# A change to a kernel

A Trainium2 kernel in raw Bass. Each change is traced through the code before it is run; then its result is given, and at the end why.

## The inputs

From the reference program:

~~~python
D_MODEL = 1024
BATCH = 1
SEQ = 256
DEPTH = 2
CHUNK = 64
Q_BLOCK = 128
D_FF = 2816
EPS = 1e-6
MLA_HEADS = 8
MLA_NOPE = 64
MLA_ROPE = 32
MLA_QK = MLA_NOPE + MLA_ROPE
MLA_V = 64
Q_LORA = 256
KV_LORA = 128
ROPE_BASE = 10000.0
RWKV_HEADS = 8
RWKV_HEAD = 64
RWKV_W = RWKV_HEADS * RWKV_HEAD
DECAY_LORA = 64
A_LORA = 64
GATE_LORA = 160
GN_EPS = 64e-5
MLA_W = MLA_HEADS * MLA_V
MIX_W = MLA_W + RWKV_W
MLA_IN = Q_LORA + KV_LORA + MLA_ROPE
RWKV_SIZES = (RWKV_W, DECAY_LORA, RWKV_W, RWKV_W, A_LORA, GATE_LORA)
RWKV_IN = sum(RWKV_SIZES)
N_IN = MLA_IN + RWKV_IN
kernel_name = 'hybrid_mla_rwkv7_macaron_encoder'
f32 = jnp.float32
_drawn_inputs = setup_inputs
def setup_inputs(seed: int = 0) -> dict:
    key = jax.random.key(seed)
    ks = jax.random.split(key, 40)
    cnt = [0]
    L = DEPTH
    def nxt():
        kk = ks[cnt[0]]
        cnt[0] += 1
        return kk
    def nrm(shape, scale):
        return jax.random.normal(nxt(), shape, jnp.float32) * scale
    def gain(shape):
        return 1.0 + nrm(shape, 0.05)
    def unif(shape, lo, hi):
        return jax.random.uniform(nxt(), shape, jnp.float32, lo, hi)
    return {
        'x': nrm((BATCH, SEQ, D_MODEL), 1.0),
        'ffn1_norm': gain((L, D_MODEL)),
        'ffn1_w_gate': nrm((L, D_MODEL, D_FF), D_MODEL ** -0.5),
        'ffn1_w_up': nrm((L, D_MODEL, D_FF), D_MODEL ** -0.5),
        'ffn1_w_down': nrm((L, D_FF, D_MODEL), D_FF ** -0.5),
        'mix_norm': gain((L, D_MODEL)),
        'w_in': nrm((L, D_MODEL, N_IN), D_MODEL ** -0.5),
        'q_lat_norm': gain((L, Q_LORA)),
        'w_q_up': nrm((L, Q_LORA, MLA_HEADS * MLA_QK), Q_LORA ** -0.5),
        'kv_lat_norm': gain((L, KV_LORA)),
        'w_kv_up': nrm((L, KV_LORA, MLA_HEADS * (MLA_NOPE + MLA_V)), KV_LORA ** -0.5),
        'q_norm': gain((L, MLA_QK)),
        'k_norm': gain((L, MLA_QK)),
        'shift_mu': unif((L, RWKV_IN), 0.0, 1.0),
        'w0': unif((L, RWKV_W), -4.0, 0.0),
        'w2': nrm((L, DECAY_LORA, RWKV_W), 0.5 * DECAY_LORA ** -0.5),
        'a0': nrm((L, RWKV_W), 0.1),
        'a2': nrm((L, A_LORA, RWKV_W), A_LORA ** -0.5),
        'g2': nrm((L, GATE_LORA, RWKV_W), GATE_LORA ** -0.5),
        'k_k': 0.85 + nrm((L, RWKV_W), 0.05),
        'k_a': gain((L, RWKV_W)),
        'r_k': nrm((L, RWKV_HEADS, RWKV_HEAD), 0.1),
        'gn_gain': gain((L, RWKV_W)),
        'gn_bias': nrm((L, RWKV_W), 0.02),
        'out_norm_mla': gain((L, MLA_W)),
        'out_norm_rwkv': gain((L, RWKV_W)),
        'w_out': nrm((L, MIX_W, D_MODEL), MIX_W ** -0.5),
        'ffn2_norm': gain((L, D_MODEL)),
        'ffn2_w_gate': nrm((L, D_MODEL, D_FF), D_MODEL ** -0.5),
        'ffn2_w_up': nrm((L, D_MODEL, D_FF), D_MODEL ** -0.5),
        'ffn2_w_down': nrm((L, D_FF, D_MODEL), D_FF ** -0.5),
    }
def setup_inputs(seed=0):
    import zlib
    import numpy as np
    out = dict(_drawn_inputs(seed))
    spreads = {}
    factors = {'k_k': 2.86, 'gn_bias': 3.239, 'ffn2_norm': 2.701}
    for name, (base, spread) in spreads.items():
        noise = np.random.default_rng([zlib.crc32(name.encode()), seed]).standard_normal(out[name].shape)
        drawn = base * np.exp(spread * noise) if base else spread * noise
        out[name] = __import__('jax').numpy.asarray(drawn.astype(out[name].dtype))
    for name, factor in factors.items():
        out[name] = (out[name] * factor).astype(out[name].dtype)
    return out
~~~

## The kernel

This version passes the check below. Parts that the changes do not touch are left out, as marked.

~~~python
from contextlib import ExitStack
import numpy as np
import concourse.bass as bass
from concourse import mybir
F32 = mybir.dt.float32
F32R = mybir.dt.float32r
BF16 = mybir.dt.bfloat16
I32 = mybir.dt.int32
ALU = mybir.AluOpType
ACT = mybir.ActivationFunctionType
AX_X = mybir.AxisListType.X
P = 128
SEQ, D, DEPTH, F = 256, 1024, 2, 2816
DT, FT = D // P, F // P
H, NOPE, ROPE, DV = 8, 64, 32, 64
QK = NOPE + ROPE
QL, KVL = 256, 128
RW, HEAD, C = 512, 64, 64
NC = SEQ // C
HP = RW // P
G = NC * HP
# ... lines 22 to 29 left out
EPS, GN_EPS = 1e-6, 64e-5
DECAY = float(np.exp(-0.5))
SCALE = float(QK) ** -0.5
# ... lines 33 to 44 left out
ROW = {}
# ... lines 46 to 64 left out
    row, col = (i % C)[:, None], np.arange(C)[None, :]
# ... lines 66 to 87 left out
        self.sem, self.names, self.n = sem, names, 0
        assert len(set(names)) == len(names)
    def at(self, rnd, name):
        return rnd * len(self.names) + (self.names.index(name) + 1)
    def step(self, name):
        assert self.names[self.n % len(self.names)] == name, (name, self.names[self.n % len(self.names)])
        self.n += 1
        return 1
# ... lines 96 to 127 left out
LO, UP = slice(0, 64), slice(64, 128)
def newton(prefix):
    return [f"{prefix}_{s}" for s in ("shift", "seed") + tuple(f"{x}{i}" for i in range(3) for x in ("sq", "err", "y"))]
# ... lines 131 to 137 stand in the diff
    return [f"mask{p}", f"max{p}", f"nmax{p}"]
def pair(name):
# ... lines 140 to 174 stand in the diff
    with ExitStack() as ctx:
# ... lines 176 to 179 left out
        bank = [ctx.enter_context(nc.psum_tensor(f"bank{i}", [P, 512], F32)) for i in range(8)]
# ... lines 181 to 189 left out
        xhi = sb("xhi", [P, DT, SEQ], F32R)
        xlo = sb("xlo", [P, DT, SEQ], F32R)
# ... lines 192 to 196 left out
        root = sb("root", [P, 3, 32])
        R = sb("R", [P, SEQ])
        scaled = sb("scaled", [P, 2, SEQ])
        ymr = sb("ymr", [P, 2])
        zeros = sb("zeros", [P, 512], BF16)
        E = sb("E", [P, G, C + 1])
        stat = sb("stat", [P, 256])
# ... lines 204 to 219 left out
        rT, kT, vT, zl, ta, lc, kk, sc, einv, kmod, gT, bonus = (unit(i) for i in range(12))
        w2a2 = unit(10)[:, 0:RW]
        kf = unit(10)
# ... lines 223 to 226 left out
        b_tok, k_tok, v_tok = (tokens[:, i] for i in range(3))
        tC, pC, uC = stacks(6), stacks(7), stacks(1)
        rec = unit(3).rearrange("p (s h i) -> p s h i", s=4, h=HP)
        yT, yN, ysc = unit(6), unit(5), unit(14)
        lat = unit(14)[:, 0:768].rearrange("p (t n) -> p t n", t=3)
        lat_sq = unit(15)[:, 0:768].rearrange("p (t n) -> p t n", t=3)
        qk = soft[:].rearrange("p (s g d) -> p s g d", s=2, g=2 * H)
# ... lines 234 to 242 left out
        ymla = unit(9).rearrange("p (t n) -> p t n", t=2)
        rqs = stat[:, 40:56]
        xlat = [sb(f"xlat{i}", [P, 3, SEQ], F32R) for i in range(2)]
        scrap2 = unit(1)
# ... lines 247 to 249 left out
        def con(name):
            lo, hi = CONST[name]
            return cst[:, lo:hi]
        ident = con("ident")
        def col(name, i=0):
            return prm[:, ROW[name] + i:ROW[name] + i + 1]
# ... lines 256 to 270 left out
        mix_dve, mix_act, mix_pe = Steps(sem("mix_dve"), MIX_V), Steps(sem("mix_act"),
                                                                       MIX_A), Steps(sem("mix_pe"), MIX_P)
# ... lines 273 to 386 left out
        def _(act):
# ... lines 388 to 431 left out
            def mixing(l):
                def ahead(i):
                    name = MIX_BLOCKS[i]
                    split(mix_block(l, name), block_width(name),
                          (half_in[name], 16 * (l + 1)) if name in half_in else None)
                def mu(t):
                    i = RW_TILES.index(t) % 2
                    act.wait_ge(mix_dve.sem, mix_dve.at(l, f"pr_{t}"))
                    nc.scalar.activation(shift[:, i, 1:SEQ + 1], scaled[:, i, :], ACT.Copy,
                                         scale=col(*mu_col(t))).then_inc(mix_act.sem, mix_act.step(f"mu_{t}"))
# ... lines 442 to 480 left out
                act.wait_ge(mix_dve.sem, mix_dve.at(l, "lat_n"))
# ... lines 482 to 492 left out
                nc.scalar.activation(zl, zl, ACT.Identity, bias=half[:, 16:17],
                                     scale=-DECAY / 2).then_inc(mix_act.sem, mix_act.step("lw"))
                act.wait_ge(mix_dve.sem, mix_dve.at(l, "sh_k3"))
                for j in range(4):
                    ins = nc.scalar.activation(sc[:, SEQ * j:SEQ * (j + 1)], kT[:, SEQ * j:SEQ * (j + 1)], ACT.Square,
                                               scale=col("k_k", j))
                ins.then_inc(mix_act.sem, mix_act.step("kksq"))
# ... lines 500 to 507 left out
                ins.then_inc(mix_act.sem, mix_act.step("kv_e"))
                ahead(13), mu("r0")
                act.wait_ge(mix_act.sem, mix_act.at(l, "kv_e"))
# ... lines 511 to 520 left out
                act.wait_ge(mix_dve.sem, mix_dve.at(l, "lc"))
                lc_g = lc.rearrange("p (g i) -> p g i", g=G)
                nc.scalar.activation(E[:, :, 1:C + 1], lc_g, ACT.Exp).then_inc(mix_act.sem, mix_act.step("E"))
                nc.scalar.activation(einv, lc, ACT.Exp, scale=-1.0).then_inc(mix_act.sem, mix_act.step("einv"))
# ... lines 525 to 533 stand in the diff
                    ins = nc.scalar.activation(kf[:, SEQ * j:SEQ * (j + 1)], ta[:, SEQ * j:SEQ * (j + 1)], ACT.Identity,
                                               bias=half[:, 8 + j:9 + j], scale=half[:, 12 + j:13 + j])
                ins.then_inc(mix_act.sem, mix_act.step("kf"))
# ... lines 537 to 546 left out
                act.wait_ge(mix_dve.sem, mix_dve.at(l, "sh_g0"))
                nc.scalar.activation(lora[:, 1, :], lora[:, 1, :], ACT.Tanh, scale=0.5)
                nc.scalar.activation(lora[64:96, 2, :], lora[64:96, 2, :], ACT.Tanh,
                                     scale=0.5).then_inc(mix_act.sem, mix_act.step("gs0"))
# ... lines 551 to 556 left out
                def kept_tokens(name, dst):
                    for b in range(2):
                        act.wait_ge(mix_pe.sem, mix_pe.at(l, f"{name}_{b}"))
                        nc.scalar.activation(dst[:, 8 * b:8 * b + 8, :], bank[6 + b][:].rearrange("p (g i) -> p g i", g=8),
                                             ACT.Copy).then_inc(mix_act.sem, mix_act.step(f"{name}_{b}"))
                def kept_qk(m):
                    hq, s = m // 2, m % 2
                    for t in range(2):
                        act.wait_ge(mix_pe.sem, mix_pe.at(l, f"Q{m}_{t}"))
# ... lines 566 to 572 stand in the diff
                kept_p(2)
                kept_p(3)
                act.wait_ge(mix_dve.sem, mix_dve.at(l, "k_c"))
# ... lines 576 to 596 left out
                act.wait_ge(mix_dve.sem, mix_dve.at(l, "yc"))
                nc.scalar.activation(ysc, yT, ACT.Square).then_inc(mix_act.sem, mix_act.step("gsq"))
                kept_prob(3)
                kept_prob(4)
                kept_prob(5)
# ... lines 602 to 614 stand in the diff
                for j in range(HP):
                    nc.scalar.activation(xhi[:, 4 + j, :], yN[:, SEQ * j:SEQ * (j + 1)], ACT.Copy,
                                         scale=col("out_norm_rwkv", j)).then_inc(mix_act.sem, mix_act.step(f"yhi{4 + j}"))
                nc.scalar.activation(ysc, yN, ACT.Square).then_inc(mix_act.sem, mix_act.step("rsq"))
# ... lines 619 to 626 left out
        def _(dve):
# ... lines 628 to 634 left out
            def rsqrt(st, rnd, prefix, n, dst=None):
                v, y, t = (root[:, i, 0:n] for i in range(3))
                def did(name, ins):
                    ins.then_inc(st.sem, st.step(f"{prefix}_{name}"))
                    dve.wait_ge(st.sem, st.at(rnd, f"{prefix}_{name}"))
                did("shift", V_.tensor_scalar(t.bitcast(I32), v.bitcast(I32), 1, None, ALU.logical_shift_right))
                did("seed",
                    V_.tensor_scalar(y.bitcast(I32), t.bitcast(I32), -1.0, float(0x5F3759DF), ALU.mult,
                                     ALU.add))
                for i in range(3):
                    did(f"sq{i}", V_.tensor_tensor(t, y, y, ALU.mult))
                    did(f"err{i}", V_.scalar_tensor_tensor(t, t, -0.5, v, ALU.mult, ALU.mult))
                    did(f"y{i}", V_.scalar_tensor_tensor(dst if dst is not None and i == 2 else y, t, 1.5, y,
                                                         ALU.add, ALU.mult))
# ... lines 649 to 736 left out
            def mixing(l):
                def ahead(i):
                    split(mix_block(l, MIX_BLOCKS[i]), block_width(MIX_BLOCKS[i]))
                def tiles(v, j):
                    return v[:, SEQ * j:SEQ * (j + 1)]
# ... lines 742 to 745 left out
                def eight(v, b):
                    return v[:, 8 * b:8 * b + 8, :]
                def bank8(i):
                    return bank[i][:].rearrange("p (g i) -> p g i", g=8)
# ... lines 750 to 758 left out
                def scale(t):
                    i = RW_TILES.index(t)
                    if i >= 2:
                        dve.wait_ge(mix_dve.sem, mix_dve.at(l, f"sh_{RW_TILES[i - 2]}"))
                    dve.wait_ge(w_used, mixed(l, t))
                    V_.tensor_tensor(scaled[:, i % 2, :], bank[MIX_TILES.index(t) % 4][:, 0:SEQ], R[:],
                                     ALU.mult).then_inc(mix_dve.sem, mix_dve.step(f"pr_{t}"))
                def mixed_with_last(t):
                    i = RW_TILES.index(t)
                    dve.wait_ge(mix_act.sem, mix_act.at(l, f"mu_{t}"))
                    m = ROW[mu_col(t)[0]] + mu_col(t)[1] - ROW["mu_r"]
                    V_.scalar_tensor_tensor(dest[t], scaled[:, i % 2, :], omm[:, m:m + 1],
                                            shift[:, i % 2, 0:SEQ], ALU.mult, ALU.add).then_inc(mix_dve.sem, mix_dve.step(f"sh_{t}"))
# ... lines 772 to 807 left out
                ins.then_inc(mix_dve.sem, mix_dve.step("lat_n"))
# ... lines 809 to 813 left out
                kg, kr, km, km2 = (v.rearrange("p (t d) -> p t d", t=2) for v in (kpe_g, kpe_r, kpe_m, kpe_m2))
                V_.tensor_tensor(kg, kpe[:], qkgain[:, 1:2, :].to_broadcast((P, 2, ROPE)),
                                 ALU.mult).then_inc(mix_dve.sem, mix_dve.step("kg"))
                dve.wait_ge(mix_dve.sem, mix_dve.at(l, "kg"))
# ... lines 818 to 822 left out
                                 ALU.mult).then_inc(mix_dve.sem, mix_dve.step("kr_m"))
                dve.wait_ge(mix_dve.sem, mix_dve.at(l, "kr_m"))
                V_.tensor_tensor(kr[:, :, lo_half], km[:, :, lo_half], km2[:, :, lo_half], ALU.subtract)
                V_.tensor_tensor(kr[:, :, hi_half], km[:, :, hi_half], km2[:, :, hi_half],
                                 ALU.add).then_inc(mix_dve.sem, mix_dve.step("kr"))
                dve.wait_ge(mix_act.sem, mix_act.at(l, "lat_hi"))
# ... lines 829 to 839 stand in the diff
                    kv = bank[4 + j][:].rearrange("p (h d) -> p h d", h=4)
                    h0 = H * t + 4 * hf
# ... lines 842 to 848 stand in the diff
                dve.wait_ge(mix_dve.sem, mix_dve.at(l, "kkms"))
                rsqrt(mix_dve, l, "kk", 16)
                V_.tensor_copy(sc.rearrange("p (g i) -> p g i", g=16),
                               root[:, 1, 0:16].unsqueeze(2).to_broadcast((P, 16, 64))).then_inc(mix_dve.sem, mix_dve.step("kkw"))
# ... lines 853 to 855 left out
                for j in range(4):
                    ins = V_.scalar_tensor_tensor(tiles(kk, j), tiles(kT, j), col("k_k", j),
                                                  bank[4 + j // 2][:, SEQ * (j % 2):SEQ * (j % 2 + 1)], ALU.mult, ALU.mult)
                ins.then_inc(mix_dve.sem, mix_dve.step("kk"))
# ... lines 860 to 867 stand in the diff
                        ins = fn(c)
                    return ins
                per_chunk(lambda c: V_.scalar_tensor_tensor(grouped(AR[:, :, 0, :])[:, c], chunked(kk)[:, c],
                                                            -1.0, E_c[:, c, :, 0:C], ALU.mult,
                                                            ALU.mult)).then_inc(mix_dve.sem, mix_dve.step("a_c"))
                dve.wait_ge(mix_dve.sem, mix_dve.at(l, "kk2"))
# ... lines 874 to 884 stand in the diff
                                     ALU.mult).then_inc(mix_dve.sem, mix_dve.step(f"p1a{b}"))
                for b in range(2):
# ... lines 887 to 912 stand in the diff
                    for b in range(2):
                        dve.wait_ge(mix_pe.sem, mix_pe.at(l, f"u{k}_{b}"))
                        V_.tensor_tensor(eight(uC, b), bank8(4 + b), lev,
# ... lines 916 to 919 left out
                def kept_gram(name):
                    for b in range(2):
                        c = b + (2 if name == "gl" else 0)
                        dve.wait_ge(mix_pe.sem, mix_pe.at(l, f"{name}_{b}"))
                        V_.tensor_tensor(M2[:, 4 * c:4 * c + 4],
                                         bank[6 + b][:].rearrange("p (g s i) -> p g s i", g=4, s=2),
# ... lines 926 to 934 stand in the diff
# ... lines 935 to 942 left out
                dve.wait_ge(mix_dve.sem, mix_dve.at(l, "rqs"))
# ... lines 944 to 973 left out
                dve.wait_ge(mix_dve.sem, mix_dve.at(l, "k_c"))
# ... lines 975 to 978 left out
                dve.wait_ge(mix_act.sem, mix_act.at(l, "gs0"))
                V_.tensor_scalar(lora[:, 1, :], lora[:, 1, :], 0.5, 0.5, ALU.mult,
                                 ALU.add).then_inc(mix_dve.sem, mix_dve.step("gs0"))
# ... lines 982 to 1020 left out
                dve.wait_ge(mix_dve.sem, mix_dve.at(l, "ye1"))
                dve.wait_ge(mix_pe.sem, mix_pe.at(l, "mean"))
                for b in range(2):
                    s = slice(512 * b, 512 * (b + 1))
                    ins = V_.tensor_tensor(yT[:, s], yT[:, s], bank[4 + b][:], ALU.subtract)
# ... lines 1026 to 1031 stand in the diff
                dve.wait_ge(mix_dve.sem, mix_dve.at(l, "gv"))
# ... lines 1033 to 1059 stand in the diff
                    ins = V_.tensor_scalar(tiles(yN, j).rearrange("p (c i) -> p c i", c=NC), y_h[:, j],
                                           col("gn_gain", j), col("gn_bias", j), ALU.mult, ALU.add)
                ins.then_inc(mix_dve.sem, mix_dve.step("gg"))
                ahead(out0 + 3)
                dve.wait_ge(mix_dve.sem, mix_dve.at(l, "gg"))
                dve.wait_ge(mix_dve.sem, mix_dve.at(l, "bonus1"))
                V_.tensor_tensor(yN, yN, bonus, ALU.add).then_inc(mix_dve.sem, mix_dve.step("gb"))
                dve.wait_ge(mix_dve.sem, mix_dve.at(l, "gb"))
# ... lines 1068 to 1094 stand in the diff
                dve.wait_ge(mix_pe.sem, mix_pe.at(l, "prm1"))
# ... lines 1096 to 1103 left out
        def _(pe):
# ... lines 1105 to 1109 left out
            def turn(out, in_):
                n = in_.shape[0]
                return nc.tensor.transpose(out, in_, ident[0:n, 0:n])
# ... lines 1113 to 1139 left out
            def keep_clock(b, n):
                for _ in range(n):
                    mm(bank[b][:], zeros[:, 0:P], zeros[:], start=True, stop=True)
# ... lines 1143 to 1191 left out
            def mixing(l):
# ... lines 1193 to 1238 left out
                tile("k2")
                pe.wait_ge(small_in, l * SMALL_IN + SMALL_IN)
                pe.wait_ge(mix_act.sem, mix_act.at(l, "tanh_w"))
                pe.wait_ge(mix_dve.sem, mix_dve.at(l, "lat_n"))
# ... lines 1243 to 1250 left out
                tile("k3")
                b = blk("kvup")
                pe.wait_ge(mix_dve.sem, mix_dve.at(l, "lat_lo"))
# ... lines 1254 to 1262 left out
                tile("r0")
                pe.wait_ge(mix_act.sem, mix_act.at(l, "kv_e"))
                pe.wait_ge(mix_dve.sem, mix_dve.at(l, "kv_e"))
# ... lines 1266 to 1272 left out
                        pe.wait_ge(mix_dve.sem, mix_dve.at(l, "kkms"))
# ... lines 1274 to 1280 left out
                tile("r1")
                pe.wait_ge(mix_dve.sem, mix_dve.at(l, "kkw"))
                pe.wait_ge(mix_act.sem, mix_act.at(l, "qe1"))
                spread_heads(4).then_inc(mix_pe.sem, mix_pe.step("kkb"))
                tile("r2"), tile("r3"), tile("v0")
                pe.wait_ge(mix_dve.sem, mix_dve.at(l, "b_c"))
# ... lines 1287 to 1291 left out
                tile("v1"), tile("v2"), tile("v3")
# ... lines 1293 to 1298 left out
                tile("g0")
                eyes = con("eyes")
                for b in range(2):
                    pe.wait_ge(mix_dve.sem, mix_dve.at(l, ("pr_v3", "pr_g0")[b]))
                    for j in range(8):
                        ins = both(bank[b][:, 64 * j:64 * (j + 1)], pC[:, 8 * b + j, :], eyes, j == 0, False,
# ... lines 1305 to 1311 stand in the diff
                    for b in range(2):
                        if name in before:
                            st, what = before[name]
                            pe.wait_ge(st.sem, st.at(l, f"{what}_{b}"))
                        out = bank[6 + b]
                        if name == "br":
                            pe.wait_ge(mix_dve.sem, mix_dve.at(l, "r_c"))
                            for j in range(8):
                                ins = both(out[:, 64 * j:64 * (j + 1)], bC[:, 8 * b + j, :], AR[:, 8 * b + j, 1, :],
                                           True, True)
                        if name in ("gk", "gl"):
                            c = b + (2 if name == "gl" else 0)
                            pe.wait_ge(mix_dve.sem, mix_dve.at(l, "k_c"))
                            for h in range(HP):
                                ins = both(out[:, P * h:P * (h + 1)], kC[:, 4 * c + h, :],
                                           AR[:, 4 * c + h].rearrange("p s i -> p (s i)"), True, True)
                        if name in ("tb", "tk", "tv"):
                            if name == "tk":
                                pe.wait_ge(mix_dve.sem, mix_dve.at(l, "k_c"))
                            if name == "tv":
                                pe.wait_ge(mix_dve.sem, mix_dve.at(l, "sh_v3"))
                            for j in range(8):
                                g = 8 * b + j
                                src = {"tb": bC[:, g, :], "tk": kC[:, g, :], "tv": vT_g[:, g // HP, g % HP, :]}[name]
                                ins = both(out[:, 64 * j:64 * (j + 1)], src, eyes, True, True)
                        if name[0] == "Q":
                            hq, s = int(name[1]) // 2, int(name[1]) % 2
                            pe.wait_ge(mix_dve.sem, mix_dve.at(l, "qr"))
# ... lines 1340 to 1346 stand in the diff
                        if k == 1:
                            pe.wait_ge(mix_dve.sem, mix_dve.at(l, "p1_1"))
                        for j in range(8):
                            g = 8 * b + j
# ... lines 1351 to 1356 stand in the diff
                        pe.wait_ge(mix_dve.sem, mix_dve.at(l, f"um{k}_{b}"))
# ... lines 1358 to 1372 left out
                        pe.wait_ge(mix_act.sem, mix_act.at(l, "gT0"))
# ... lines 1374 to 1383 left out
                        pe.wait_ge(mix_act.sem, mix_act.at(l, "gT1"))
# ... lines 1385 to 1430 left out
                def turned_prob(i):
                    b, m = i // 3, i % 3
                    if i == 1:
                        pe.wait_ge(mix_dve.sem, mix_dve.at(l, "bonus0"))
# ... lines 1435 to 1442 stand in the diff
                def attended(h):
                    b, j = h // 4, h % 4
                    if j == 0:
# ... lines 1446 to 1460 stand in the diff
                    ins = mm(bank[4 + b][:], con("meanbd"), yT[:, 512 * b:512 * (b + 1)], start=True, stop=True)
                ins.then_inc(mix_pe.sem, mix_pe.step("mean"))
# ... lines 1463 to 1468 stand in the diff
                for j in range(8):
# ... lines 1470 to 1490 stand in the diff
                                    wlo[:, b.slot, s], k % 4 == 0, k % 4 == 3, skip_group_check=True)
# ... lines 1492 to 1498 left out
                pe.wait_ge(mix_dve.sem, mix_dve.at(l, "gy"))
# ... lines 1500 to 1506 left out
                ins.then_inc(mix_pe.sem, mix_pe.step("rms"))
# ... lines 1508 to 1542 left out
~~~

## The check

Each version is built for the chip and then run in the instruction-level simulator with its race detector on. The run must end, and the outputs must be finite and agree with the reference within bounds. A version can fail by a data race, a semaphore race, a deadlock, NaN or inf, wrong values, a read of memory that it has not written, or a refusal by the build. The simulator fills memory that was never written with NaN and refuses most reads of bytes that still belong to an earlier tile.

## Change 1, to the kernel above

~~~diff
--- before.py
+++ after.py
@@ -131,7 +131,7 @@
 NORM_V = [f"lo{i}" for i in range(4)] + ["ms"] + newton("norm") + ["row"]
 NORM_A = [f"hi{i}" for i in range(4)] + ["sq"]
 LV = range(1, LEVELS + 1)
-FILLS = {0: ("tb",), 1: ("tv", "br"), 2: ("tk", "gk"), 3: ("gl",), 4: ("Q0", "Q1"), 5: ("Q2", "Q3")}
+FILLS = {1: ("tv", "br"), 2: ("tk", "gk"), 3: ("gl",), 4: ("Q0", "Q1"), 5: ("Q2", "Q3")}
 def tile_steps(t, *more):
     return [f"pr_{t}", f"sh_{t}"] + list(more)
 def max_steps(p):
@@ -140,35 +140,34 @@
     return [f"{name}_{b}" for b in range(2)]
 MIX_V = (["prm1", "prm", "omm", "half_wa", "one_k", "half_k", "qkcol"] + NORM_V
          + ["pr_q0", "pr_q1", "pr_kv"] + tile_steps("gp") + tile_steps("wa", "lat_ms", *newton("lat")) + tile_steps("k0")
-         + tile_steps("k1", "lat_n") + tile_steps("k2", "kg", "kr_m", "kr", "lat_lo") + tile_steps("k3", "lc", "kv_e")
-         + tile_steps("r0", "kkms", *newton("kk"), "kkw") + tile_steps("r1", "kk", "kk2") + tile_steps("r2", "a_c", "b_c")
-         + tile_steps("r3") + tile_steps("v0", "kmod") + tile_steps("v1", "p1a0", "p1a1", "p1_0", "p1_1")
-         + tile_steps("v2", "kss", "qkms", *newton("qk"), "rqs") + tile_steps("v3", "r_c") + tile_steps("g0")
-         + ["t0_0", "t0_1"]
-         + pair("um1") + pair("tb") + ["k_c", "tc1_0"] + pair("br") + ["tc1_1"]
+         + tile_steps("k1", "lat_n") + tile_steps("k2", "kg", "kr_m", "kr", "lat_lo") + tile_steps("k3", "kv_e")
+         + tile_steps("r0", "lc", "kkms", *newton("kk"), "kkw") + tile_steps("r1", "kk", "kk2", "a_c", "b_c") + tile_steps("r2")
+         + tile_steps("r3") + tile_steps("v0", "p1a0", "p1a1", "p1_0", "p1_1") + tile_steps("v1")
+         + tile_steps("v2", "kmod") + tile_steps("v3", "r_c") + ["pr_g0", "t0_0", "t0_1", "sh_g0"]
+         + pair("um1") + ["kss", "qkms"] + newton("qk") + ["rqs", "k_c", "tc1_0"] + pair("br") + ["tc1_1"]
          + pair("um2") + ["kn", "kx", "tc2_0"] + pair("gk") + ["tc2_1", "qg"]
          + pair("um3") + pair("gl") + ["qr_m"] + pair("tc3") + ["qr"]
          + pair("um4") + ["rk", "gs0", "gs1"] + pair("tc4") + pair("um5")
          + ["x0", "u0", "s0"] + max_steps(0) + ["x1", "u1", "sa1", "s1"] + max_steps(1)
          + ["ye0", "x2", "bonus0", "bonus1", "u2"] + max_steps(2) + ["sa2", "s2", "x3", "u3"] + max_steps(3)
-         + ["ye1", "pT1", "pT2", "yc", "rinv", "gv"] + newton("gv") + ["gvw", "o", "ylo0", "ylo1", "gy", "gg", "gb", "gm", "yms"] + newton("ym")
-         + [f"ylo{4 + j}" for j in range(HP)]
+         + ["ye1", "pT1", "pT2", "yc", "rinv", "o0", "gv"] + newton("gv") + ["gvw", "o1", "ylo0", "ylo1", "gy", "ylo2", "ylo3", "gg", "gb", "gm"]
+         + [f"ylo{4 + j}" for j in range(HP)] + ["yss", "yms"] + newton("ym")
          + [f"resm{i}" for i in range(4)] + ["rms"] + newton("rms"))
 MIX_A = (NORM_A + ["lat_sq", "mu_gp", "mu_wa", "tanh_w", "mu_k0", "mu_k1", "kpe", "kpsq", "mu_k2", "lat_hi", "tz", "ta",
-                   "mu_k3", "lw", "kksq", "kv_e", "mu_r0", "ksq0", "qe0", "qe1", "E", "einv", "mu_r1", "ksq", "mu_r2",
-                   "qsq0", "mu_r3", "kf", "mu_v0", "m1_0", "m1_1", "qsq", "mu_v1", "mu_v2", "mu_v3", "mu_g0", "gs0"]
-         + pair("tv") + pair("pc1") + pair("tk") + pair("pc2") + pair("pc3")
+                   "mu_k3", "lw", "kksq", "kv_e", "mu_r0", "ksq0", "qe0", "qe1", "E", "einv", "mu_r1", "ksq", "qsq0",
+                   "mu_r2", "mu_r3", "kf", "mu_v0", "m1_0", "m1_1", "qsq", "mu_v1", "mu_v2", "mu_v3", "mu_g0", "gs0"]
+         + pair("tb") + pair("tv") + pair("pc1") + pair("tk") + pair("pc2") + pair("pc3")
          + pair("Q0") + pair("Q1") + pair("pc4") + pair("Q2") + pair("Q3") + pair("pc5")
-         + ["gT0", "ex0", "gT1", "ex1", "ex2", "pT0", "ex3", "gsq", "pT3", "pT4", "pT5", "yhi0", "yhi1", "ysq"]
+         + ["gT0", "ex0", "gT1", "ex1", "ex2", "pT0", "ex3", "gsq", "pT3", "pT4", "pT5", "yhi0", "yhi1", "ysq0", "yhi2", "yhi3", "ysq"]
          + [f"yhi{4 + j}" for j in range(HP)] + ["rsq"])
 MIX_P = (["prm1", "prm", "rb", "latss", "latb", "peT", "z", "a", "kkss", "kkb", "gb0", "gb1", "tp0", "tp1", "ti0", "ti1"]
-         + pair("tb")
          + [x for k in LV for x in [f"u{k}_0", f"u{k}_1"]
+            + (pair("tb") if k == 1 else [])
             + [y for b in range(2) for y in (pair(FILLS[k][b]) if b < len(FILLS[k]) else [])
                + ([f"t{k}_{b}"] if k < LEVELS else []) + [f"p{k}_{b}"]]]
          + ["x0", "sc0", "u0", "gup_0", "s0", "y0", "gup_1", "x1", "sc1", "u1", "s1", "y1", "bsum_0", "bsum_1", "x2", "u2", "sc2",
-            "s2", "y2", "x3", "u3", "sc3", "y3", "pT0", "pT1", "pT2", "mean", "pT3", "pT4", "pT5", "var", "pv",
-            "gvb", "yT0", "yT1", "rms", "sum0", "sum1", "sum2"])
+            "s2", "y2", "x3", "u3", "sc3", "y3", "pT0", "pT1", "pT2", "mean", "pv0", "pT3", "pT4", "pT5", "var",
+            "yT0", "pv1", "gvb", "yT1", "rms", "sum0", "sum1", "sum2"])
 def mu_col(tile):
     return {"wa": ("mu_wa", 0), "g0": ("mu_g", 0), "gp": ("mu_g2", 0)}.get(tile) or (f"mu_{tile[0]}", int(tile[1]))
 def build(nc, x, par, w, consts, out):
@@ -525,9 +524,10 @@
                 ahead(16), mu("r1")
                 act.wait_ge(mix_dve.sem, mix_dve.at(l, "kv_e"))
                 squares("ksq", 1, H, 2 * H, True)
-                ahead(17), mu("r2")
+                ahead(17)
                 act.wait_ge(mix_act.sem, mix_act.at(l, "qe1"))
                 squares("qsq0", 0, 0, H, True)
+                mu("r2")
                 ahead(18), mu("r3")
                 act.wait_ge(mix_act.sem, mix_act.at(l, "ta"))
                 for j in range(4):
@@ -566,7 +566,8 @@
                         nc.scalar.activation(qkT[s][hq][0:QK, :, P * t:P * (t + 1)],
                                              bank[6 + t][0:QK, :].rearrange("p (h n) -> p h n", h=4), ACT.Copy,
                                              scale=qkcol[0:QK, s:s + 1]).then_inc(mix_act.sem, mix_act.step(f"Q{m}_{t}"))
-                act.wait_ge(mix_dve.sem, mix_dve.at(l, "rqs"))
+                act.wait_ge(mix_act.sem, mix_act.at(l, "qsq"))
+                kept_tokens("tb", b_tok)
                 kept_tokens("tv", v_tok)
                 kept_p(1)
                 kept_tokens("tk", k_tok)
@@ -602,13 +603,13 @@
                 for i in range(2):
                     act.wait_ge(mix_pe.sem, mix_pe.at(l, f"yT{i}"))
                     for f in (2 * i, 2 * i + 1):
-                        ins = nc.scalar.activation(xhi[:, f, :], bank[2 + i][:, SEQ * (f % 2):SEQ * (f % 2 + 1)],
-                                                   ACT.Copy, scale=col("out_norm_mla", f))
-                    ins.then_inc(mix_act.sem, mix_act.step(f"yhi{i}"))
-                for t in range(2):
-                    ins = nc.scalar.activation(scrap2[:, 512 * t:512 * (t + 1)], ymla[:, t, :], ACT.Square,
-                                               accum_out=stat[:, 160 + t:161 + t])
-                ins.then_inc(mix_act.sem, mix_act.step("ysq"))
+                        nc.scalar.activation(xhi[:, f, :], bank[6 if i else 2][:, SEQ * (f % 2):SEQ * (f % 2 + 1)],
+                                             ACT.Copy, scale=col("out_norm_mla", f)).then_inc(mix_act.sem, mix_act.step(f"yhi{f}"))
+                    for t in range(2):
+                        ins = nc.scalar.activation(scrap2[:, 512 * t + SEQ * i:512 * t + SEQ * (i + 1)],
+                                                   ymla[:, t, SEQ * i:SEQ * (i + 1)], ACT.Square,
+                                                   accum_out=stat[:, 160 + 2 * i + t:161 + 2 * i + t])
+                    ins.then_inc(mix_act.sem, mix_act.step("ysq" if i else "ysq0"))
                 out0 = MIX_BLOCKS.index("out0")
                 ahead(out0 + 3), ahead(out0 + 4), ahead(out0 + 5)
                 act.wait_ge(mix_dve.sem, mix_dve.at(l, "gm"))
@@ -829,11 +830,6 @@
                 V_.tensor_tensor(xlat[1][:], lat, xlat[0][:].bitcast(F32),
                                  ALU.subtract).then_inc(mix_dve.sem, mix_dve.step("lat_lo"))
                 scale("k3"), ahead(11), mixed_with_last("k3")
-                dve.wait_ge(mix_act.sem, mix_act.at(l, "lw"))
-                for j in range(4):
-                    ins = V_.tensor_tensor_scan(tiles(lc, j), con("reset"), tiles(zl, j), 0.0, ALU.mult, ALU.add)
-                ins.then_inc(mix_dve.sem, mix_dve.step("lc"))
-                ahead(12)
                 dve.wait_ge(w_used, mixed(l, "kvup"))
                 for j in (2, 3):
                     t, hf = j // 2, j % 2
@@ -842,7 +838,12 @@
                     V_.tensor_copy(qk[:, 1, h0:h0 + 4, 0:NOPE], kv[:, :, 0:NOPE])
                     ins = V_.tensor_copy(V[:, t, 4 * hf:4 * hf + 4, :], kv[:, :, NOPE:])
                 ins.then_inc(mix_dve.sem, mix_dve.step("kv_e"))
+                ahead(12)
                 scale("r0"), ahead(13), mixed_with_last("r0")
+                dve.wait_ge(mix_act.sem, mix_act.at(l, "lw"))
+                for j in range(4):
+                    ins = V_.tensor_tensor_scan(tiles(lc, j), con("reset"), tiles(zl, j), 0.0, ALU.mult, ALU.add)
+                ins.then_inc(mix_dve.sem, mix_dve.step("lc"))
                 dve.wait_ge(mix_pe.sem, mix_pe.at(l, "kkss"))
                 V_.tensor_scalar(root[:, 0, 0:16], bank[7][:, 0:16], 1e-24, None,
                                  ALU.max).then_inc(mix_dve.sem, mix_dve.step("kkms"))
@@ -860,8 +861,6 @@
                 dve.wait_ge(mix_dve.sem, mix_dve.at(l, "kk"))
                 dve.wait_ge(mix_act.sem, mix_act.at(l, "einv"))
                 V_.scalar_tensor_tensor(lc, ta, 1.0, kk, ALU.add, ALU.mult).then_inc(mix_dve.sem, mix_dve.step("kk2"))
-                scale("r2"), ahead(17), mixed_with_last("r2")
-                dve.wait_ge(mix_act.sem, mix_act.at(l, "einv"))
                 E_c = E[:].rearrange("p (h c) i -> p c h i", h=HP)
                 def per_chunk(fn):
                     for c in range(NC):
@@ -874,11 +873,9 @@
                 per_chunk(lambda c: V_.scalar_tensor_tensor(grouped(bC)[:, c], chunked(lc)[:, c], 0.5,
                                                             chunked(einv)[:, c], ALU.mult,
                                                             ALU.mult)).then_inc(mix_dve.sem, mix_dve.step("b_c"))
+                scale("r2"), ahead(17), mixed_with_last("r2")
                 scale("r3"), ahead(18), mixed_with_last("r3")
                 scale("v0"), ahead(19), mixed_with_last("v0")
-                dve.wait_ge(mix_act.sem, mix_act.at(l, "kf"))
-                V_.tensor_tensor(kmod, kT, kf, ALU.mult).then_inc(mix_dve.sem, mix_dve.step("kmod"))
-                scale("v1"), ahead(20), mixed_with_last("v1")
                 for b in range(2):
                     dve.wait_ge(mix_act.sem, mix_act.at(l, f"m1_{b}"))
                     V_.tensor_tensor(eight(pC, b), bank8(4 + b), con("level1T").unsqueeze(1).to_broadcast((P, 8, C)),
@@ -887,26 +884,19 @@
                     dve.wait_ge(mix_dve.sem, mix_dve.at(l, f"p1a{b}"))
                     V_.tensor_tensor(eight(pC, b), eight(pC, b), con("eyes").unsqueeze(1).to_broadcast((P, 8, C)),
                                      ALU.add).then_inc(mix_dve.sem, mix_dve.step(f"p1_{b}"))
+                scale("v1"), ahead(20), mixed_with_last("v1")
                 scale("v2"), ahead(21), mixed_with_last("v2")
-                dve.wait_ge(mix_act.sem, mix_act.at(l, "qsq"))
-                V_.tensor_tensor(stat[:, 16:32].rearrange("p (t h) -> p t h", t=2),
-                                 stat[:, 16:32].rearrange("p (t h) -> p t h", t=2),
-                                 stat[:, 32:34].unsqueeze(2).to_broadcast((P, 2, H)),
-                                 ALU.add).then_inc(mix_dve.sem, mix_dve.step("kss"))
-                dve.wait_ge(mix_dve.sem, mix_dve.at(l, "kss"))
-                V_.tensor_scalar(root[:, 0, :], stat[:, 0:32], 1.0 / QK, EPS, ALU.mult,
-                                 ALU.add).then_inc(mix_dve.sem, mix_dve.step("qkms"))
-                dve.wait_ge(mix_dve.sem, mix_dve.at(l, "qkms"))
-                rsqrt(mix_dve, l, "qk", 32)
-                V_.tensor_scalar(rqs, root[:, 1, 0:16], SCALE, None, ALU.mult).then_inc(mix_dve.sem, mix_dve.step("rqs"))
+                dve.wait_ge(mix_act.sem, mix_act.at(l, "kf"))
+                V_.tensor_tensor(kmod, kT, kf, ALU.mult).then_inc(mix_dve.sem, mix_dve.step("kmod"))
                 scale("v3"), ahead(22), mixed_with_last("v3")
                 per_chunk(lambda c: V_.tensor_tensor(grouped(AR[:, :, 1, :])[:, c], chunked(rT)[:, c],
                                                      E_c[:, c, :, 1:C + 1],
                                                      ALU.mult)).then_inc(mix_dve.sem, mix_dve.step("r_c"))
-                scale("g0"), ahead(23), mixed_with_last("g0")
+                scale("g0")
                 for b in range(2):
                     dve.wait_ge(mix_pe.sem, mix_pe.at(l, f"ti{b}"))
                     V_.tensor_copy(eight(tC, b), bank8(b)).then_inc(mix_dve.sem, mix_dve.step(f"t0_{b}"))
+                ahead(23), mixed_with_last("g0")
                 upper = con("upper").rearrange("p (s i) -> p s i", s=2)
                 def masked_u(k):
                     lev = con("level")[:, 64 * (k - 1):64 * k].unsqueeze(1).to_broadcast((P, 8, C))
@@ -926,9 +916,17 @@
                                          upper.unsqueeze(1).to_broadcast((P, 4, 2, C)),
                                          ALU.mult).then_inc(mix_dve.sem, mix_dve.step(f"{name}_{b}"))
                 masked_u(1)
-                for b in range(2):
-                    dve.wait_ge(mix_pe.sem, mix_pe.at(l, f"tb_{b}"))
-                    V_.tensor_copy(eight(b_tok, b), bank8(6 + b)).then_inc(mix_dve.sem, mix_dve.step(f"tb_{b}"))
+                dve.wait_ge(mix_act.sem, mix_act.at(l, "qsq"))
+                V_.tensor_tensor(stat[:, 16:32].rearrange("p (t h) -> p t h", t=2),
+                                 stat[:, 16:32].rearrange("p (t h) -> p t h", t=2),
+                                 stat[:, 32:34].unsqueeze(2).to_broadcast((P, 2, H)),
+                                 ALU.add).then_inc(mix_dve.sem, mix_dve.step("kss"))
+                dve.wait_ge(mix_dve.sem, mix_dve.at(l, "kss"))
+                V_.tensor_scalar(root[:, 0, :], stat[:, 0:32], 1.0 / QK, EPS, ALU.mult,
+                                 ALU.add).then_inc(mix_dve.sem, mix_dve.step("qkms"))
+                dve.wait_ge(mix_dve.sem, mix_dve.at(l, "qkms"))
+                rsqrt(mix_dve, l, "qk", 32)
+                V_.tensor_scalar(rqs, root[:, 1, 0:16], SCALE, None, ALU.mult).then_inc(mix_dve.sem, mix_dve.step("rqs"))
                 dve.wait_ge(mix_dve.sem, mix_dve.at(l, "kmod"))
                 per_chunk(lambda c: V_.tensor_tensor(grouped(kC)[:, c], chunked(kmod)[:, c],
                                                      chunked(einv)[:, c], ALU.mult)).then_inc(mix_dve.sem, mix_dve.step("k_c"))
@@ -1026,6 +1024,18 @@
                 ins.then_inc(mix_dve.sem, mix_dve.step("yc"))
                 dve.wait_ge(mix_act.sem, mix_act.at(l, "ex3"))
                 V_.reciprocal(stat[:, 144:160], stat[:, 128:144]).then_inc(mix_dve.sem, mix_dve.step("rinv"))
+                dve.wait_ge(mix_dve.sem, mix_dve.at(l, "rinv"))
+                rinv = stat[:, 144:160].rearrange("p (b t j) -> p b t j", b=4, t=2)
+                def normalised(i):
+                    dve.wait_ge(mix_pe.sem, mix_pe.at(l, f"pv{i}"))
+                    for t in range(2):
+                        s = slice(SEQ * i, SEQ * (i + 1))
+                        ins = V_.tensor_tensor(ymla[:, t, s].rearrange("p (b j d) -> p b j d", b=2, j=2),
+                                               bank[t][:, s].rearrange("p (b j d) -> p b j d", b=2, j=2),
+                                               rinv[:, 2 * i:2 * i + 2, t, :].unsqueeze(3).to_broadcast((P, 2, 2, DV)),
+                                               ALU.mult)
+                    ins.then_inc(mix_dve.sem, mix_dve.step(f"o{i}"))
+                normalised(0)
                 dve.wait_ge(mix_pe.sem, mix_pe.at(l, "var"))
                 V_.tensor_scalar(root[:, 0, 0:16], bank[4][:, 0:16], GN_EPS, None,
                                  ALU.add).then_inc(mix_dve.sem, mix_dve.step("gv"))
@@ -1033,27 +1043,20 @@
                 rsqrt(mix_dve, l, "gv", 16)
                 V_.tensor_copy(sc.rearrange("p (g i) -> p g i", g=16),
                                root[:, 1, 0:16].unsqueeze(2).to_broadcast((P, 16, 64))).then_inc(mix_dve.sem, mix_dve.step("gvw"))
-                dve.wait_ge(mix_dve.sem, mix_dve.at(l, "rinv"))
-                dve.wait_ge(mix_pe.sem, mix_pe.at(l, "pv"))
-                rinv = stat[:, 144:160].rearrange("p (b t j) -> p b t j", b=4, t=2)
-                for t in range(2):
-                    ins = V_.tensor_tensor(ymla[:, t, :].rearrange("p (b j d) -> p b j d", b=4, j=2),
-                                           bank[t][:].rearrange("p (b j d) -> p b j d", b=4, j=2),
-                                           rinv[:, :, t, :].unsqueeze(3).to_broadcast((P, 4, 2, DV)), ALU.mult)
-                ins.then_inc(mix_dve.sem, mix_dve.step("o"))
+                normalised(1)
                 out0 = MIX_BLOCKS.index("out0")
-                for i in range(2):
-                    dve.wait_ge(mix_act.sem, mix_act.at(l, f"yhi{i}"))
-                    for f in (2 * i, 2 * i + 1):
-                        ins = V_.scalar_tensor_tensor(xlo[:, f, :], bank[2 + i][:, SEQ * (f % 2):SEQ * (f % 2 + 1)],
-                                                      col("out_norm_mla", f), xhi[:, f, :].bitcast(F32), ALU.mult,
-                                                      ALU.subtract)
-                    ins.then_inc(mix_dve.sem, mix_dve.step(f"ylo{i}"))
+                def low_part(f):
+                    dve.wait_ge(mix_act.sem, mix_act.at(l, f"yhi{f}"))
+                    V_.scalar_tensor_tensor(xlo[:, f, :], bank[6 if f > 1 else 2][:, SEQ * (f % 2):SEQ * (f % 2 + 1)],
+                                            col("out_norm_mla", f), xhi[:, f, :].bitcast(F32), ALU.mult,
+                                            ALU.subtract).then_inc(mix_dve.sem, mix_dve.step(f"ylo{f}"))
+                low_part(0), low_part(1)
                 dve.wait_ge(mix_pe.sem, mix_pe.at(l, "gvb"))
                 for b in range(2):
                     s = slice(512 * b, 512 * (b + 1))
                     ins = V_.tensor_tensor(yT[:, s], yT[:, s], bank[4 + b][:], ALU.mult)
                 ins.then_inc(mix_dve.sem, mix_dve.step("gy"))
+                low_part(2), low_part(3)
                 dve.wait_ge(mix_dve.sem, mix_dve.at(l, "gy"))
                 y_h = yT.rearrange("p (c h i) -> p h c i", c=NC, h=HP)
                 for j in range(HP):
@@ -1068,27 +1071,30 @@
                 dve.wait_ge(mix_act.sem, mix_act.at(l, "gT1"))
                 V_.tensor_tensor(yN, yN, gT, ALU.mult).then_inc(mix_dve.sem, mix_dve.step("gm"))
                 ahead(out0 + 4)
-                dve.wait_ge(mix_act.sem, mix_act.at(l, "ysq"))
-                V_.tensor_scalar(root[:, 0, 0:2], stat[:, 160:162], 1.0 / (H * DV), EPS, ALU.mult,
-                                 ALU.add).then_inc(mix_dve.sem, mix_dve.step("yms"))
-                dve.wait_ge(mix_dve.sem, mix_dve.at(l, "yms"))
-                rsqrt(mix_dve, l, "ym", 2, ymr[:])
                 for j in range(HP):
                     dve.wait_ge(mix_act.sem, mix_act.at(l, f"yhi{4 + j}"))
                     V_.scalar_tensor_tensor(xlo[:, 4 + j, :], tiles(yN, j), col("out_norm_rwkv", j),
                                             xhi[:, 4 + j, :].bitcast(F32), ALU.mult,
                                             ALU.subtract).then_inc(mix_dve.sem, mix_dve.step(f"ylo{4 + j}"))
                 ahead(out0 + 5)
+                dve.wait_ge(mix_act.sem, mix_act.at(l, "ysq"))
+                V_.tensor_tensor(root[:, 2, 0:2], stat[:, 160:162], stat[:, 162:164],
+                                 ALU.add).then_inc(mix_dve.sem, mix_dve.step("yss"))
+                dve.wait_ge(mix_dve.sem, mix_dve.at(l, "yss"))
+                V_.tensor_scalar(root[:, 0, 0:2], root[:, 2, 0:2], 1.0 / (H * DV), EPS, ALU.mult,
+                                 ALU.add).then_inc(mix_dve.sem, mix_dve.step("yms"))
+                dve.wait_ge(mix_dve.sem, mix_dve.at(l, "yms"))
+                rsqrt(mix_dve, l, "ym", 2, ymr[:])
                 dve.wait_ge(w_used, mixed(l, "out3"))
                 for i in range(4):
                     V_.scalar_tensor_tensor(x_quarter(i), bank[i][:], ymr[:, i % 2:i % 2 + 1], x_quarter(i), ALU.mult,
                                             ALU.add).then_inc(mix_dve.sem, mix_dve.step(f"resm{i}"))
+                ahead(out0 + 6)
                 dve.wait_ge(mix_pe.sem, mix_pe.at(l, "rms"))
                 V_.tensor_scalar(root[:, 0, 0:2], bank[0][:, 0:2], 1.0 / RW, EPS, ALU.mult,
                                  ALU.add).then_inc(mix_dve.sem, mix_dve.step("rms"))
                 dve.wait_ge(mix_dve.sem, mix_dve.at(l, "rms"))
                 rsqrt(mix_dve, l, "rms", 2)
-                ahead(out0 + 6)
                 ahead(out0 + 7)
             dve.wait_ge(const_in, 16)
             for l in range(DEPTH):
@@ -1305,7 +1311,7 @@
                                    skip_group_check=True)
                     ins.then_inc(mix_pe.sem, mix_pe.step(f"ti{b}"))
                 vT_g = vT.rearrange("p (h c i) -> p c h i", h=HP, c=NC)
-                before = {"tv": (mix_dve, "tb"), "br": (mix_act, "tv"), "tk": (mix_dve, "br"), "gk": (mix_act, "tk"),
+                before = {"tv": (mix_act, "tb"), "br": (mix_act, "tv"), "tk": (mix_dve, "br"), "gk": (mix_act, "tk"),
                           "gl": (mix_dve, "gk"), "Q0": (mix_dve, "gl"), "Q1": (mix_act, "Q0"), "Q2": (mix_act, "Q1"),
                           "Q3": (mix_act, "Q2")}
                 def fill(name):
@@ -1340,7 +1346,6 @@
                             for j in range(4):
                                 ins = turn(out[0:QK, P * j:P * (j + 1)], qk[:, s, H * b + 4 * hq + j, :])
                         ins.then_inc(mix_pe.sem, mix_pe.step(f"{name}_{b}"))
-                fill("tb")
                 for k in LV:
                     for b in range(2):
                         pe.wait_ge(mix_dve.sem, mix_dve.at(l, f"t0_{b}" if k == 1 else f"tc{k - 1}_{b}"))
@@ -1351,6 +1356,8 @@
                             ins = both(bank[4 + b][:, 64 * j:64 * (j + 1)], M1[:, g, 0, :], tC[:, g, :], True, True)
                         ins.then_inc(mix_pe.sem, mix_pe.step(f"u{k}_{b}"))
                     last = k == LEVELS
+                    if k == 1:
+                        fill("tb")
                     for b in range(2):
                         if b < len(FILLS[k]):
                             fill(FILLS[k][b])
@@ -1435,8 +1442,8 @@
                     if i > 1:
                         st = mix_dve if i in (3, 4) else mix_act
                         pe.wait_ge(st.sem, st.at(l, f"pT{i - 2}"))
-                    if i % 3 == 0:
-                        pe.wait_ge(mix_act.sem, mix_act.at(l, f"ex{2 * b + 1}"))
+                    if i == 0:
+                        pe.wait_ge(mix_act.sem, mix_act.at(l, "ex1"))
                     for j in range(4):
                         ins = turn(bank[6 + i % 2][:, P * j:P * (j + 1)], prob[:, 4 * b + j, P * m:P * (m + 1)])
                     ins.then_inc(mix_pe.sem, mix_pe.step(f"pT{i}"))
@@ -1446,15 +1453,22 @@
                         st = mix_act if b else mix_dve
                         pe.wait_ge(st.sem, st.at(l, f"pT{3 * b + 2}"))
                         if b:
-                            pe.wait_ge(st.sem, st.at(l, "pT4"))
+                            pe.wait_ge(mix_dve.sem, mix_dve.at(l, "o0"))
                         else:
                             pe.wait_ge(mix_act.sem, mix_act.at(l, "pT0"))
                     s, n = slice(DV * h, DV * (h + 1)), slice(P * j, P * (j + 1))
                     mm(bank[0][:, s], probT[3 * b][:, n], V[:, 0, h, :], start=True, stop=True)
                     mm(bank[1][:, s], probT[3 * b + 1][:, n], V[:, 0, h, :], start=True, stop=False)
                     ins = mm(bank[1][:, s], probT[3 * b + 2][:, n], V[:, 1, h, :], start=False, stop=True)
-                    if h == H - 1:
-                        ins.then_inc(mix_pe.sem, mix_pe.step("pv"))
+                    if j == 3:
+                        ins.then_inc(mix_pe.sem, mix_pe.step(f"pv{b}"))
+                def turned_out(i):
+                    pe.wait_ge(mix_dve.sem, mix_dve.at(l, f"o{i}"))
+                    for f in (2 * i, 2 * i + 1):
+                        for t in range(2):
+                            ins = turn(bank[6 if i else 2][:, SEQ * (f % 2) + P * t:SEQ * (f % 2) + P * (t + 1)],
+                                       ymla[:, t, P * f:P * (f + 1)])
+                    ins.then_inc(mix_pe.sem, mix_pe.step(f"yT{i}"))
                 turned_prob(0), turned_prob(1), turned_prob(2)
                 pe.wait_ge(mix_dve.sem, mix_dve.at(l, "ye1"))
                 for b in range(2):
@@ -1463,6 +1477,8 @@
                 keep_clock(0, 4)
                 for h in range(4):
                     attended(h)
+                pe.wait_ge(mix_act.sem, mix_act.at(l, "ex3"))
+                keep_clock(2, 4)
                 for i in range(3, 6):
                     turned_prob(i)
                 pe.wait_ge(mix_act.sem, mix_act.at(l, "gsq"))
@@ -1470,21 +1486,16 @@
                     ins = mm(bank[4][:, 2 * j:2 * j + 2], ysc[:, P * j:P * (j + 1)], con("meanbd")[:, 0:P:64],
                              start=True, stop=True)
                 ins.then_inc(mix_pe.sem, mix_pe.step("var"))
-                keep_clock(2, 4)
+                turned_out(0)
+                keep_clock(3, 3)
                 for h in range(4, 8):
                     attended(h)
                 pe.wait_ge(mix_dve.sem, mix_dve.at(l, "gvw"))
                 spread_heads(4).then_inc(mix_pe.sem, mix_pe.step("gvb"))
-                pe.wait_ge(mix_dve.sem, mix_dve.at(l, "o"))
-                for i in range(2):
-                    for f in (2 * i, 2 * i + 1):
-                        for t in range(2):
-                            ins = turn(bank[2 + i][:, SEQ * (f % 2) + P * t:SEQ * (f % 2) + P * (t + 1)],
-                                       ymla[:, t, P * f:P * (f + 1)])
-                    ins.then_inc(mix_pe.sem, mix_pe.step(f"yT{i}"))
+                turned_out(1)
                 def output(k):
                     b = blk(f"out{k}")
-                    pe.wait_ge(mix_dve.sem, mix_dve.at(l, "ylo1" if k < 4 else f"ylo{k}"))
+                    pe.wait_ge(mix_dve.sem, mix_dve.at(l, f"ylo{k}"))
                     for q in range(4):
                         n, s = slice(P * (q % 2), P * (q % 2 + 1)), slice(512 * (q // 2), 512 * (q // 2 + 1))
                         ins = three(bank[4 * (k // 4) + q][:], xhi[:, k, n], xlo[:, k, n], whi[:, b.slot, s],
~~~

### Trace

1. Hunks in order.
 - `FILLS`: key 0 goes.
 - `MIX_V`, `MIX_A`, `MIX_P`: names reordered; `o0/o1`, `ylo0..3`, `yhi0..3`, `ysq0`, `yss`, `pv0/pv1` are new.
 - ACT: `mu("r2")` follows `qsq0`; the wait on `rqs` becomes `qsq`; `kept_tokens("tb", b_tok)` moves to ACT (banks 6, 7).
 - ACT end: `yhi{f}` per tile from bank 2 or 6; squares per half into `stat[:,160:164]`.
 - DVE: `lc` after `sh_r0`; `a_c`, `b_c` before `r2`; `kmod` to `v2`; `t0` before `sh_g0`; `kss..rqs` after `um1`.
 - DVE end: `normalised(i)`, `low_part(f)`, `yss`, `ym` late, `ahead(out0 + 6)` earlier.
 - PE: `before["tv"]`, `fill("tb")` inside level 1, the `ex` wait, the `o0` wait, `turned_out`, `keep_clock` on banks 2 and 3, `output` waiting on `ylo{k}`.

2. Do names and code agree? For DVE, `sh_k3, kv_e, pr_r0, sh_r0, lc, kkms` matches the new code, as do `kk, kk2, a_c, b_c, pr_r2` and `pr_g0, t0_0, t0_1, sh_g0`. At the end the code gives `rinv, o0, gv, ..., gvw, o1, ylo0, ylo1, gy, ylo2, ylo3, gg, gb, gm, ylo4..7, yss, yms`, as listed. ACT gives `yhi0, yhi1, ysq0, yhi2, yhi3, ysq`. PE gives `u1_0, u1_1, tb_0, tb_1, tv_0...` and `mean, pv0, pT3..5, var, yT0, pv1, gvb, yT1`. `step` asserts do not fire on the printed lines.

3. Does moving `lc` starve ACT? ACT does `lw`, `kksq`, `kv_e`, `mu_r0`, `ksq0`, `qe0`, `qe1`, then waits `lc`. DVE before `lc` needs `kvup` used, `pr_r0` and `mu_r0`, all ahead of ACT's `lc` wait. No cycle.

4. Are `a_c` and `b_c` still ordered after `einv`? The removed wait has a twin: `dve.wait_ge(mix_act.sem, mix_act.at(l, "einv"))` stands before `kk2`, so E and einv are complete. `kk2` overwrites `lc` only after both Exp reads. `a_c` has the `kk` wait and `b_c` the printed `kk2` wait.

5. `kmod` reads `kT` (unit 1) and `kf` (unit 10). `uC` is unit 1 and `um1` writes it later, on the same queue, behind several waited steps. `kf` is complete through the `kf` wait. `k_c` waits `kmod`. That closes.

6. `tb` on ACT: PE writes banks 6 and 7; ACT waits `tb_b` and copies; PE's `tv` fill waits `mix_act` `tb_b`. ACT's own order also puts `tb` before `tv` in the list. PE `sa`-type readers of `b_tok` lie in omitted lines. Since `tv` (ACT) increments the same semaphore after `tb`, any wait on a later ACT step includes it. Dropping `rqs` removes an ACT wait on DVE; its replacement `qsq` is where ACT finished its squares. `stat` writes by DVE are unaffected.

7. Can DVE hang between `um1` and `tb`? DVE's `br` needs PE fill `br`, which needs ACT `tv`, which needs ACT `tb` and `mu_g0`, `gs0`; `sh_g0` precedes `um1`. No cycle.

8. Probability turns. For i = 3, the `ex3` wait is now explicit before `keep_clock(2, 4)`, which also protects the scores in bank 2 that ACT reads. `attended(4)` waits `pT5`, and as ACT increments one monotone semaphore in list order, `pT4` is included. The `o0` wait keeps `attended(4..7)` from writing banks 0 and 1 while DVE reads columns 0:256. The Trainium skill states that a collision counts by bank and quadrant, not by column, so this order is needed, and it is there.

9. `turned_out(0)` writes bank 2 after `o0`; `turned_out(1)` writes bank 6 after `o1`. Bank 6 last held `pT4`, read by ACT before `pT5`, on which PE waited. `o1` also frees banks 0 and 1. `keep_clock(3, 3)` writes bank 3, which `yT1` no longer uses. These close.

10. Statistics: ACT writes `stat[:,160:162]` for i = 0 and `162:164` for i = 1; `yss` sums them after `ysq`, and the waits `yss`, `yms` order the root writes. 512 columns remain the divisor (`H * DV`). The sums are right.

11. Who reads bank 2 last before `output` overwrites it? The reads are
 - ACT: `bank[6 if i else 2][:, SEQ * (f % 2):...]` for f = 0 (columns 0:256) and f = 1 (columns 256:512);
 - DVE: `low_part(0)` and `low_part(1)` over the same columns, signalling `ylo0` and `ylo1`.
 The writer is `three(bank[4 * (k // 4) + q][:], ...)`: for k = 0, q = 0..3 it writes banks 0, 1, 2, 3 whole, with `k % 4 == 0` as start.

12. What does `output(0)` wait on? Formerly `"ylo1" if k < 4`, which covered all four low parts. Now `f"ylo{k}"`, hence `ylo0`. When `ylo0` reaches its value, DVE has finished f = 0, which required only `yhi0`. `low_part(1)` still has to wait for `yhi1` and read `bank[2][:, 256:512]`; ACT may still be reading the same half for `yhi1`. PE meanwhile runs q = 0, q = 1, then q = 2 onto bank 2.

13. Does an earlier PE wait cover this? The last ones before it are `gvw`, and `o1` in `turned_out(1)`. In DVE's list `o1` stands before `ylo0`, so it says nothing of `ylo1`. The printed `pe.wait_ge(..."gy")` has a count past `ylo1`, and would close it if `output(0)` came after. It stands below the `output` definition, behind seven omitted lines, which the change leaves alone. Whether `output(0)` is called there cannot be read. `gy` is what frees banks 4 and 5, which k = 4 writes first, so that wait naturally belongs before the second half, and the first four outputs go ahead of it. `ylo1` for k = 1 arrives too late, since k = 0 has already written bank 2.

14. The other half: bank 6 is read by `low_part(2)` and `low_part(3)`; k = 4 writes bank 6 at q = 2 but waits `ylo4`, which follows `ylo3`. That half closes. `xlo[:,k]` and `xhi[:,k]` are each covered by their own `ylo{k}`.

15. `ahead(out0 + 6)` moves ahead of the `rms` wait, after `out3` is used; nothing in that points to a cycle.

16. Weighing: the names agree and no cycle was found. The one open access is PE's `output(0)`, q = 2, writing bank 2 while `yhi1` on ACT and `ylo1` on DVE read it, with only `ylo0` waited. The Trainium skill says such a pair is a PSUM collision even at disjoint columns. Wrong values could follow too, but the unordered access is met first. The forecast is a data race on bank 2, with the omitted call lines as the reservation.

Verdict before the run: it fails with a data race (chance of passing: 13 in 100).

### Result

The version failed with a data race.

~~~text
PsumBankConflict: PSUM bank conflict (core 0): DVE READ(bank2) and the earlier Activation READ(bank2) both use PSUM bank 2, partitions 0-31, and nothing orders them: the earlier instruction is Activation instruction #287 and engine DVE is only synchronized with Activation instructions through #286.
Prior Instruction I-988 : ACT Activation out=[dt.float32r@xhi_set+256:[[2048, 128], [1, 256]]] in=[dt.float32@bank2_set+256:[[512, 128], [1, 256]], 0, dt.float32@prm_set+71:[[80, 128], [1, 1]], 0] func=ActivationFunctionType.Copy  update:S[mix_act]++1
Current Instruction I-2425 : DVE TensorScalarPtr wait:S[mix_act]>=78 out=[dt.float32r@xlo_set:[[2048, 128], [1, 256]]] in=[dt.float32@bank2_set:[[512, 128], [1, 256]], dt.float32@prm_set+70:[[80, 128], [1, 1]], dt.float32@xhi_set:[[2048, 128], [1, 256]]] op0=AluOpType.mult reverse0=False op1=AluOpType.subtract reverse1=False apply_transpose=False is_tensor_scalar_addr=False is_scalar_tensor_tensor=True is_tensor_tensor_scan=False negate_second_output=False  update:S[mix_dve]++1
~~~

## Trying a fix

The message names two reads: ACT #287 copies `bank2` from column 256 into `xhi` from 256, which is `yhi1`; the DVE instruction reads `bank2` from column 0 into `xlo`, which is `low_part(0)`. Its wait `mix_act>=78` is `yhi0` and covers ACT only through #286. So ACT may start f = 1 while DVE reads f = 0. The Trainium skill's PSUM page counts two reads on one bank and quadrant as a collision, whatever the columns. The per-tile `yhi{f}` set it off; formerly `yhi1` closed each pair. DVE must wait for the pair's last copy, `f | 1`; bank 6 has the same slip at f = 2. Steps 12 and 13 found the PE counterpart: `output(0)` writes bank 2 on `ylo0`, before `ylo1`; it needs `ylo1`.

~~~diff
--- before.py
+++ after.py
@@ -1047,5 +1047,5 @@
                 out0 = MIX_BLOCKS.index("out0")
                 def low_part(f):
-                    dve.wait_ge(mix_act.sem, mix_act.at(l, f"yhi{f}"))
+                    dve.wait_ge(mix_act.sem, mix_act.at(l, f"yhi{f | 1}"))
                     V_.scalar_tensor_tensor(xlo[:, f, :], bank[6 if f > 1 else 2][:, SEQ * (f % 2):SEQ * (f % 2 + 1)],
                                             col("out_norm_mla", f), xhi[:, f, :].bitcast(F32), ALU.mult,
@@ -1496,5 +1496,5 @@
                 def output(k):
                     b = blk(f"out{k}")
-                    pe.wait_ge(mix_dve.sem, mix_dve.at(l, f"ylo{k}"))
+                    pe.wait_ge(mix_dve.sem, mix_dve.at(l, f"ylo{max(k, 1)}"))
                     for q in range(4):
                         n, s = slice(P * (q % 2), P * (q % 2 + 1)), slice(512 * (q // 2), 512 * (q // 2 + 1))
~~~

DVE now reads bank 2 after `yhi1` and bank 6 after `yhi3`, while PE writes bank 2 only after `ylo1`. No step is added, so the counts stand. ACT needs only `yT0` or `yT1` for these copies, and both follow DVE's `o0` and `o1`, so no cycle appears. The remaining risk is a second fault near the end, in the moved `ym` and `ahead(out0 + 6)` or in left-out lines; a pass is more likely than not. Chance of passing: 84 in 100.

The patched version passed the check.

The run confirms that `yhi{f | 1}` orders the reads in bank 2; bank 6's half and the `ylo{max(k, 1)}` hunk were not tested alone, and the patched version was not run on a chip. The `ylo{max(k, 1)}` hunk rests on a guess at where left-out lines call `output(0)`. The patch cures the fault, giving up overlap of `low_part` with its pair's second copy. "formerly `yhi1` closed each pair": `yhi0` closed the first. "PE writes bank 2 only after `ylo1`": `turned_out(0)` writes it earlier.

## Why change 1 failed

The deciding rule is the one on the PSUM page that the try names: two engines collide on one bank and quadrant, reads against reads and disjoint columns included. Before the change, ACT gave one increment, `yhi{i}`, after both copies from `bank[2 + i]`, so DVE read a bank only when ACT had finished with it. On a chip (not run), overlapping reads would raise `PSUM_COLLISION` and mostly return wrong data, by that page.

The trace in hindsight. Right outcome, wrong pair: steps 11 to 13 put PE's `output(0)` against the reads of bank 2, while the message names two readers, DVE and ACT.
Step 8 held the bank-and-quadrant part of the deciding rule, and step 11 listed both readers, but they were never set against each other.
Step 14, "That half closes", holds for PE's write only and is false of the bank: `low_part(2)` waited `yhi2` only, while the copy for `yhi3` also reads bank 6.
Step 16, "The one open access", is false: the reader pairs in banks 2 and 6 were open.
Step 1 is wrong that `ylo0..3` and `yhi0..3` are all new names: `ylo0`, `ylo1`, `yhi0` and `yhi1` stood in the old lists.
The PE suspicion rested on left-out call lines, and no run shows it. In the patched version `output(0)` waits `ylo1`, so it is closed either way.

To carry over. When one increment for a pair of PSUM tiles is split per tile, check whether the tiles share a bank and a quadrant: a second engine released by the first tile can then meet the first engine's access to the other, and two reads collide as well.
